# A change to a kernel

A Trainium2 kernel in raw Bass. Each change is traced through the code before it is run; then its result is given, and at the end why.

## The inputs

From the reference program:

~~~python
D_MODEL = 1024
BATCH = 1
SEQ = 1024
DEPTH = 1
D_MIX = D_MODEL
RET_HEADS = 4
RET_QK_DIM = 64
RET_V_DIM = 128
RET_QK = RET_HEADS * RET_QK_DIM
RET_WIDTH = RET_HEADS * RET_V_DIM
GDN_HEADS = 4
GDN_HEAD_DIM = 128
GDN_WIDTH = GDN_HEADS * GDN_HEAD_DIM
CONV_K = 4
CONV_CH = 3 * GDN_WIDTH
CHUNK = 128
ROPE_BASE = 10000.0
NORM_EPS = 1e-6
PEER_HEADS = 8
PEER_KEYS = 128
PEER_EXPERTS = PEER_KEYS * PEER_KEYS
PEER_QDIM = 256
PEER_HALF = PEER_QDIM // 2
PEER_TOPK = 16
PEER_BLOCK = 128
SPLITS = (RET_QK, RET_QK, RET_WIDTH, RET_WIDTH, GDN_WIDTH, GDN_WIDTH, GDN_WIDTH, GDN_WIDTH, GDN_HEADS, GDN_HEADS)
IN_COLS = sum(SPLITS)
kernel_name = 'hybrid_retention_gdn_peer'
_drawn_inputs = setup_inputs
def setup_inputs(seed: int = 0) -> dict:
    key = jax.random.key(seed)
    ks = jax.random.split(key, 16)
    f32 = jnp.float32
    def nrm(k, shape, scale):
        return jax.random.normal(k, shape, f32) * scale
    x = nrm(ks[0], (BATCH, SEQ, D_MODEL), 1.0)
    ln1_w = 1.0 + nrm(ks[1], (DEPTH, D_MODEL), 0.02)
    w_in = nrm(ks[2], (DEPTH, D_MODEL, IN_COLS), D_MODEL ** -0.5)
    ret_norm_w = 1.0 + nrm(ks[3], (DEPTH, RET_WIDTH), 0.02)
    conv_w = nrm(ks[4], (DEPTH, CONV_K, CONV_CH), CONV_K ** -0.5)
    A_log = jnp.log(jax.random.uniform(ks[5], (DEPTH, GDN_HEADS), f32, 1.0, 16.0))
    dt = jnp.exp(jax.random.uniform(ks[6], (DEPTH, GDN_HEADS), f32, np.log(1e-3), np.log(1e-1)))
    dt_bias = dt + jnp.log(-jnp.expm1(-dt))
    gdn_norm_w = 1.0 + nrm(ks[7], (DEPTH, GDN_HEAD_DIM), 0.02)
    w_out = nrm(ks[8], (DEPTH, D_MIX, D_MODEL), D_MIX ** -0.5)
    ln2_w = 1.0 + nrm(ks[9], (DEPTH, D_MODEL), 0.02)
    peer_wq = nrm(ks[10], (DEPTH, D_MODEL, PEER_HEADS * PEER_QDIM), D_MODEL ** -0.5)
    peer_keys = nrm(ks[11], (DEPTH, PEER_HEADS, 2, PEER_KEYS, PEER_HALF), PEER_HALF ** -0.5)
    peer_u = nrm(ks[12], (DEPTH, PEER_EXPERTS, D_MODEL), D_MODEL ** -0.5)
    peer_v = nrm(ks[13], (DEPTH, PEER_EXPERTS, D_MODEL), PEER_HEADS ** -0.5)
    lnf_w = 1.0 + nrm(ks[14], (D_MODEL,), 0.02)
    return {'x': x, 'ln1_w': ln1_w, 'w_in': w_in, 'ret_norm_w': ret_norm_w, 'conv_w': conv_w,
            'A_log': A_log, 'dt_bias': dt_bias, 'gdn_norm_w': gdn_norm_w, 'w_out': w_out,
            'ln2_w': ln2_w, 'peer_wq': peer_wq, 'peer_keys': peer_keys, 'peer_u': peer_u,
            'peer_v': peer_v, 'lnf_w': lnf_w}
def setup_inputs(seed=0):
    import zlib
    import numpy as np
    out = dict(_drawn_inputs(seed))
    spreads = {}
    factors = {'ret_norm_w': 43.566, 'gdn_norm_w': 40.732, 'lnf_w': 23.71, 'ln2_w': 17.854}
    for name, (base, spread) in spreads.items():
        noise = np.random.default_rng([zlib.crc32(name.encode()), seed]).standard_normal(out[name].shape)
        drawn = base * np.exp(spread * noise) if base else spread * noise
        out[name] = __import__('jax').numpy.asarray(drawn.astype(out[name].dtype))
    for name, factor in factors.items():
        out[name] = (out[name] * factor).astype(out[name].dtype)
    return out
~~~

## The kernel

This version passes the check below. Parts that the changes do not touch are left out, as marked.

~~~python
from contextlib import ExitStack
import concourse.bass as bass
import numpy as np
from concourse import mybir
ALU = mybir.AluOpType
ACT = mybir.ActivationFunctionType
AX = mybir.AxisListType.X
F32 = mybir.dt.float32
U32 = mybir.dt.uint32
P = 128
D = 1024
KT = D // P
SEQ = 1024
NCH = SEQ // P
H = 4
DV = 128
EPS = 1e-6
WB = 256
IN_BLOCKS, OUT_BLOCKS, Q_BLOCKS = 14, 4, 8
BLOCKS = IN_BLOCKS + OUT_BLOCKS + Q_BLOCKS
PH, TOPK, KEYS = 8, 16, 128
SLOTS = PH * TOPK
PAIRS = SLOTS // 2
STEPS = NCH * PAIRS
LAG = 1
RING = 10
DIAGS = 6
DOTS = 16
LEVELS = 7
LOWEST = -3.0e38
CANDS = 4 * TOPK + (TOPK - 4) * 4
# ... lines 32 to 38 stand in the diff
IN_NAMES = ("gk", "gq", "gv", "rqk", "rv", "rg", "gz")
LATE_NAMES, LATE_EVENTS = IN_NAMES[3:], ("qk_in", "vr_in", "gR_in", "gG_in")
AHEAD = {"start": (0,), "alone": (0,), "first": (0, 1), "second": ()}
def uses_of(kind):
    def projection(name, event, m=1, i=0):
# ... lines 44 to 50 stand in the diff
        if kind == "start":
            steps = {level + 1: names for level, names in steps.items()}
        return (own((f"P{i}", "inv_P", LEVELS - 1, i - 1)) + steps.get(i, [])
                + own((f"Q{i}", "inv_T", LEVELS - 1, i - 1), (f"R{i}", "inv_TT", LEVELS, i)))
    both = int(kind == "start")
    xT = projection("xT0", "hT", 2, both), projection("xT1", "hT", 2, 1)
    uses = [u for pair in zip(*xT) for u in pair]
    for i, name in ((1, "gk"), (0, "gq"), (2, "gv")):
        if i == (0 if kind == "start" else 1):
# ... lines 60 to 73 stand in the diff
    outs, h2T = own(("out0", "x2", 2, 0), ("out1", "x2", 2, 1)), own(("h2T0", "h2T", 2, both), ("h2T1", "h2T", 2, 1))
    rep = own(*[(f"rep{i}", "rep", 4, i) for i in range(4)])
    if kind == "start":
        uses += mT0 + mixed[1:] + mT1 + h2T + own(("q0a", "first_q", 1, 0), ("s0a", "first_s", 1, 0),
                                              ("q0b", "qT", 4, 0), ("s0b", "scores", 4, 0)) + rep
        for i in range(1, 4):
            uses += own((f"q{i}", "qT", 4, i), (f"s{i}", "scores", 4, i))
        return uses
    uses += mixed + mT0 + mT1 + outs + h2T
    for g in range(2):
        uses += own(*[(f"q{i}", "qT", 4, i) for i in (2 * g, 2 * g + 1)])
        uses += own(*[(f"s{i}", "scores", 4, i) for i in (2 * g, 2 * g + 1)])
    return uses + rep
KINDS = ("start", "alone", "first", "second")
USES = {kind: uses_of(kind) for kind in KINDS}
NUSES = {kind: len(USES[kind]) for kind in KINDS}
def started(per, n):
# ... lines 91 to 108 stand in the diff
def loads_of(buffer, k):
# ... lines 110 to 115 stand in the diff
        self.n, self.kind, self.pair = n, KIND[n], KIND[0:n].count("first")
        self.rows_loads = n + 1 - KIND[0:n + 1].count("second")
        self.set = int(self.kind == "second")
        self.ahead = AHEAD[self.kind]
# ... lines 120 to 131 stand in the diff
    return window(n)[1] - window(n)[0]
class Stream:
    def __init__(self, peer_turn, parts=1, known=lambda step: True):
        self.peer_turn, self.parts, self.known, self.done = peer_turn, parts, known, 0
    def __call__(self, place):
        end = min(place - 1e-6, STEPS + LAG)
        while (self.done + 1) / self.parts - 1 < end:
            if not self.known(self.done // self.parts):
                assert self.done // self.parts >= end
                break
            self.peer_turn(*(divmod(self.done, self.parts) if self.parts > 1 else (self.done,)))
            self.done += 1
def chunks(upto, route, mix):
    for n in range(-1, NCH):
        first, last = window(n)
        route(n, lambda f: upto(first + f * (last - first)))
# ... lines 148 to 156 stand in the diff
def build(nc, x, w, w_ab, keysT, uv_tab, cols, rows, head_rows, tables, rope, qdec, small, out):
    with ExitStack() as ctx:
        def sb(name, shape, dt=F32):
            return ctx.enter_context(nc.sbuf_tensor(name, [P, *shape], dt))
        def sem(name):
            return ctx.enter_context(nc.semaphore(name))
        tab = sb("tab", [TAB, P])
        ident, causal, ones = (tab[:, i, :] for i in range(3))
        level_mask = [tab[:, 3 + i, :] for i in range(LEVELS)]
        ret_decay = tab[:, 3 + LEVELS:3 + LEVELS + H, :]
# ... lines 167 to 170 left out
        lnT = sb("lnT", [2, KT])
# ... lines 172 to 178 left out
        w_ab_sb = sb("w_ab_sb", [KT, 2 * H])
        keys_sb = sb("keys_sb", [16, P])
        wbuf = [sb(f"wbuf{i}", [KT, WB]) for i in range(2)]
        acc = [sb(f"acc{i}", [D]) for i in range(2)]
        rowbuf = sb("rowbuf", [D])
        actT = sb("actT", [KT, P])
        actT_ahead = sb("actT_ahead", [KT, P])
        x_ahead = actT_ahead[:, :, :].rearrange("p k t -> p (k t)")
        qk_r = [sb(f"qk_r{i}", [2 * H, 2, 32]) for i in range(2)]
        v_r = [sb(f"v_r{i}", [H, DV]) for i in range(2)]
        gate_r = [sb(f"gate_r{i}", [H, DV]) for i in range(2)]
        gate_g = [sb(f"gate_g{i}", [H, DV]) for i in range(2)]
# ... lines 191 to 211 left out
        NT, attnT, T, TT, Pm, kbe, vb, kbT = (half(i) for i in range(8))
# ... lines 213 to 219 left out
        of_q, of_k, root = slice(64, 68), slice(68, 72), slice(72, 80)
# ... lines 221 to 224 left out
        top_v, top_if, best = piece(0, 16), piece(1, 16), piece(2, PH)
# ... lines 226 to 238 left out
        y_ps = [ctx.enter_context(nc.psum_tensor(f"y_ps{i}", [P, 512], F32)) for i in range(2)]
        per_chunk = {
            "ss1": 1, "sqrt1": 1, "rstd1": 1, "x_norm": 1, "rot": 1, "ret_qd": 1, "ret_out_ready": 1, "sqrt_ret": 1,
            "ret_mixed": 1, "conv_done": 3, "silu_conv": 3, "sq": 1, "beta_k": 1, "sp_in": 1, "exp_ab": 1,
            "ln_ab": 1, "beta_g": 1, "diff": 1, "exp_diff": 1, "small_exp": 1, "kst_scale": 1, "qd": 1,
            "kbe": 1, "T_init": 1, "gdn_ss": 1, "sqrt_gdn": 1, "mixed": 1, "ss2": 1, "sqrt2": 1, "rstd2": 1,
            "gated": PAIRS, "gelu": PAIRS, "y_sum": 2, "yss": 1, "sqrt_y": 1, "y_out": 1,
# ... lines 246 to 254 stand in the diff
        start_up, other_half = sem("start_up"), sem("other_half")
        w_loaded = [sem(f"w_loaded{i}") for i in range(2)]
        w_free = sem("w_free")
        early_loaded = [sem(f"early_loaded{i}") for i in range(RING)]
        uv_loaded = [sem(f"uv_loaded{i}") for i in range(RING)]
        u_used, v_used, diag_made = sem("u_used"), sem("v_used"), sem("diag_made")
        mix_chain, peer_chain = sem("mix_chain"), sem("peer_chain")
        late_in, rope_loaded = sem("late_in"), sem("rope_loaded")
# ... lines 263 to 273 stand in the diff
                eng.wait_ge(*event_before(name, n))
        def chosen(n, g):
            return sum(len(groups) for groups in GROUPS[0:n]) + g + 1
        def group_of(n, pair):
# ... lines 278 to 289 stand in the diff
                return wbuf[i][:, :, :], w_loaded[i]
            return uv[i][:, :, :].rearrange("p z (k c) -> p (z k) c", c=WB), early_loaded[i]
        block = ctx.enter_context(nc.Block())
        @block.sync
        def _(sp):
            sp.dma_start(rowbuf[:, :], x[0]).then_inc(x_loaded, 16)
            sp.dma_start(ident, tables[:, 0, :]).then_inc(first_in, 16)
            sp.dma_start(lnT[:, :, :], cols[:, 0:2 * KT].rearrange("p (z k) -> p z k", z=2)).then_inc(first_in, 16)
            loads = [0]
            def weights(blocks):
                for b in blocks:
                    k = loads[0]
                    loads[0] += 1
                    if earlier(k) is not None:
                        sp.wait_ge(*consumed(earlier(k)))
                    into, loaded = weight_home(k)
                    sp.dma_start(into, w[b]).then_inc(loaded, 16)
            weights(range(2))
            for dst, src in ((w_ab_sb[:, :, :], w_ab), (headsb[:, :], head_rows.partition_broadcast(P)),
                             (conv_w[:, :, :], cols[:, 2 * KT:2 * KT + 48].rearrange("p (c j) -> p c j", j=4)),
                             (tab[:, 1:, :], tables[:, 1:, :]), (normw[:, :], cols[:, 2 * KT + 48:])):
                sp.dma_start(dst, src).then_inc(const_in, 16)
            for n in range(NCH):
# ... lines 313 to 316 left out
                if c.kind == "first":
                    sp.dma_start(x_ahead, x[n + 1]).then_inc(ahead_loaded, 16)
                if c.kind != "second":
# ... lines 320 to 324 left out
                if n + 1 < NCH and KIND[n + 1] != "second":
# ... lines 326 to 328 left out
        def _(pool):
# ... lines 330 to 347 left out
        def _(pe):
            pe.wait_ge(first_in, 16 * N_FIRST)
            mm, tr = nc.tensor.matmul, nc.tensor.transpose
            def peer_turn(step):
# ... lines 352 to 359 left out
                for z in range(2):
                    for j in range(2):
                        i = 2 * s + j
                        done = mm(y_ps[z][64 * j:64 * j + 64, :], diag[:, i % DIAGS, :],
                                  uv[i % RING][:, 1, 512 * z:512 * z + 512], start=(s % PAIRS == 0),
                                  stop=(s % PAIRS == PAIRS - 1), skip_group_check=True)
                done.then_inc(v_used, 1)
            upto = Stream(peer_turn)
            used, blk = [0], [0]
            def take(n, name):
                u = used[0]
                assert ALL_USES[u][:2] == (n, name), (ALL_USES[u], n, name)
                used[0] += 1
                if u >= BANKS:
                    of, _, taken, _, i, ahead = ALL_USES[u - BANKS]
                    pe.wait_ge(*event(taken, of + ahead, i))
                return bank[u % BANKS]
            def given(ins):
                ins.then_inc(full, 1)
# ... lines 379 to 383 left out
            def weight_block():
                k = blk[0]
                blk[0] += 1
                at_, loaded = weight_home(k)
                pe.wait_ge(loaded, 16 * loads_of(BUFFER[k], k))
                return at_
            def project(n, name, product, sources, between):
                banks = [take(n, name + "+" * a) for a in range(len(sources))]
                for half_ in range(2):
                    wb = weight_block()
                    for b, src in zip(banks, sources):
# ... lines 395 to 397 left out
                        elif src is sources[-1]:
                            last.then_inc(w_free, 1)
# ... lines 400 to 405 left out
            def cols_product(b, half_, wb, src):
                for i in range(2):
                    o = P * (2 * half_ + i)
                    for k in range(KT):
                        last = mm(b[:, o:o + P], wb[:, k, P * i:P * i + P], src[:, k, :],
                                  start=(k == 0), stop=(k == KT - 1))
                return last
            def by_head(n, name, lhs, rhs):
                b = take(n, name)
                for h in range(H):
                    last = mm(b[:, P * h:P * h + P], lhs[:, h, :], rhs[:, h, :], start=True, stop=True)
                given(last)
            def all_rows(n, name, rhs):
                given(mm(take(n, name)[:, :], ones, rhs.rearrange("p h t -> p (h t)"), start=True, stop=True))
            def late_products():
                for i in range(4):
                    if i >= 2:
                        pe.wait_ge(*event(LATE_EVENTS[i - 2], 0))
                    for half_ in range(2):
                        wb = weight_block()
                        for k in range(KT):
                            last = mm(y_ps[i % 2][:, WB * half_:WB * half_ + WB], actT[:, k, :], wb[:, k, :],
                                      start=(k == 0), stop=(k == KT - 1))
                            if k == KT - 1:
                                last.then_inc(late_made if half_ else w_free, 1)
                            yield
                blocks = []
                for i in range(4):
                    if i % 2 == 0:
                        pe.wait_ge(*event(LATE_EVENTS[2 + i // 2], 0))
                    if i == 0:
                        pe.wait_ge(*event("mT", 0, 0))
                    blocks.append(weight_block())
                    for k in range(KT // 2):
                        out_product(blocks, i, k)
                        yield
                pe.wait_ge(*event("mT", 0, 1))
                for i in range(4):
                    for k in range(KT // 2, KT):
                        last = out_product(blocks, i, k)
                        if k == KT - 1:
                            last.then_inc(late_made if i % 2 else w_free, 1)
                        yield
# ... lines 449 to 454 stand in the diff
                for i, t in enumerate(tiles):
                    last = mm(b[:, P * i:P * i + P], qT[:, t, :], keys_sb[:, t, :], start=True, stop=True)
                given(last)
            def sub_scores(n, which):
                for j in which:
                    pe.wait_ge(*event("qT", n, j))
# ... lines 461 to 469 stand in the diff
                    for j in range(2):
                        if n == 0 and j == 1:
                            pe.wait_ge(other_half, 1)
                        transposes(n, f"xT{j}" + "+" * a,
                                   lambda i: rows_in[:, P * (4 * j + i):P * (4 * j + i) + P], 4)
                def gate_product(a, src):
                    b = take(n, "ab" + "+" * a)
# ... lines 477 to 489 stand in the diff
                for name in names:
                    project(n, name, cols_product if name in ("gq", "gk", "gv") else rows_product, projected, between)
                    if n == 0 and name == "gk":
                        pe.wait_ge(const_in, 16 * N_CONST)
                        gate_product(0, actT)
# ... lines 495 to 506 stand in the diff
                given(mm(take(n, "gc")[:, 0:H], causal, st[:, 20:24], start=True, stop=True))
                all_rows(n, "gc_row", T[:, :, :])
                pe.wait_ge(*event("sq", n))
                b = take(n, "ss")
                for i in range(2 * H):
                    last = mm(b[:, i:i + 1], norms[:, i, :], ones[:, 0:1], start=True, stop=True)
                given(last)
# ... lines 514 to 520 left out
                transposes(n, "vT", lambda i: conv[:, 8 + i, :], 4)
                turn()
                pe.wait_ge(*event("kbT", n))
                by_head(n, "kk", conv[:, 4:8, :], kbT)
# ... lines 525 to 530 left out
                def ret_scores():
                    pe.wait_ge(*event("ret_qd", n))
                    b = take(n, "ret_s")
                    for h in range(H):
                        last = mm(b[:, P * h:P * h + P], retT[:, 2 + h // 2, :], ret_qz[:, h, :], start=True, stop=True)
                    given(last)
                def ret_out():
                    pe.wait_ge(*event("ret_s", n))
                    pe.wait_ge(*event("vr_in", n))
                    follows(pe, "ret_state", n)
                    b = take(n, "ret_out")
                    for h in range(H):
                        last = mm(b[:, P * h:P * h + P], ret_s[:, h, :], v_r[c.set][:, h, :], start=True, stop=(n == 0))
# ... lines 544 to 558 left out
                for i in range(1, LEVELS):
                    pe.wait_ge(*(event("inv_TT", n, 0) if i == 1 else event("inv_T", n, i - 2)))
# ... lines 561 to 565 left out
                    pe.wait_ge(*event("inv_TT", n, i - 1))
# ... lines 567 to 571 left out
                if n == 0:
                    pe.wait_ge(*event("ret_mixed", n))
                    mixed_transposes(0)
                pe.wait_ge(*event("inv_TT", n, LEVELS - 1))
# ... lines 576 to 600 left out
                pe.wait_ge(*event("mixed", n))
# ... lines 602 to 607 left out
                else:
                    pe.wait_ge(*event("ret_mixed", n))
# ... lines 610 to 652 left out
            def route(n, at):
                if n == 0:
                    rest_of_queries(at)
                elif n > 0:
                    steps = iter(range(1, 5))
# ... lines 658 to 669 left out
        def _(act):
            A = nc.scalar.activation
            def peer_turn(step):
                if step < STEPS:
# ... lines 674 to 676 left out
                    for j in range(2):
                        made = A(gated[:, step % 2, j, :], stack, ACT.Copy, scale=gate[n % 2][:, j, pair:pair + 1])
                    made.then_inc(S["gated"], 1)
                    act.wait_ge(u_used, 2 * step + 2)
                    d0 = 2 * step % DOTS
                    A(gelu[:, step % 2, :], dots[:, d0:d0 + 2], ACT.Gelu).then_inc(S["gelu"], 1)
# ... lines 683 to 686 left out
                    for j in range(2):
                        made = A(diag[:, (2 * step + j) % DIAGS, :], gated[:, step % 2, j, :], ACT.Copy,
                                 scale=gelu[:, step % 2, j:j + 1])
                    made.then_inc(diag_made, 1)
                if step % PAIRS == LAG and step > LAG:
                    finish(step // PAIRS - 1)
            def finish(n):
                act.wait_ge(*event("y_sum", n, 1))
                A(h2[n % 2][:, 0, :], acc[n % 2][:, :], ACT.Square, accum_out=st[:, 60:61]).then_inc(S["yss"], 1)
                act.wait_ge(*event("yss", n))
                A(st[:, 59:60], st[:, 60:61], ACT.Sqrt, bias=eps_col[:, 0:1], scale=1.0 / D).then_inc(S["sqrt_y"], 1)
                act.wait_ge(*event("y_out", n))
                act.dma_start(out[n], acc[n % 2][:, :]).then_inc(y_stored, 16)
            upto = Stream(peer_turn)
            def heads(ap):
                return ap[:, :].rearrange("p (h t) -> p h t", t=P)
            def put(name, use, dst, c, f=ACT.Copy, **kw):
                A(dst, heads(filled(act, use, c)), f, **kw).then_inc(S[name], 1)
            def columns(name, use, dst, scale, c):
                b = filled(act, use, c)
                for i in range(4):
                    last = A(dst(i), b[:, P * i:P * i + P], ACT.Copy, scale=scale(i))
                last.then_inc(S[name], 1)
            def inputs(c, at):
                n, ahead = c.n, c.ahead
                at(0.14)
                if n == 0:
                    act.wait_ge(start_up, 3)
                    A(st[:, 84:85], eps_col[:, 0:1], ACT.Sqrt)
                mine = slice(0, D // 2 if n == 0 else D)
                junk = actT[:, :, :].rearrange("p k t -> p (k t)")
                for a in ahead:
# ... lines 719 to 721 left out
                    else:
                        act.wait_ge(x_loaded, 16 * c.rows_loads)
                    A(junk, x_ahead if a else rowbuf[:, :], ACT.Square, accum_out=st[:, 61 * a:61 * a + 1]
                      ).then_inc(S["ss1"], 1)
                for a in ahead:
# ... lines 727 to 733 stand in the diff
                    A(rows_in[:, mine], rows_in[:, mine], ACT.Copy, scale=st[:, 61 * a + 2:61 * a + 3]
# ... lines 735 to 741 stand in the diff
                        columns("hT", f"xT{j}" + "+" * a, lambda i: (actT_ahead if a else actT)[:, 4 * j + i, :],
                                lambda i: lnT[:, 0, 4 * j + i:4 * j + i + 1], c)
                if n == 0:
                    for dst, src in ((ret_qdec[:, :, :], qdec), (smalls[:, :], small),
                                     (keys_sb[:, :, :], keysT), (lnf_row[:, :], rows.partition_broadcast(P))):
                        act.dma_start(dst, src).then_inc(late_in, 16)
                    act.wait_ge(const_in, 16 * N_CONST)
                    A(exp_a[:, :], a_log, ACT.Exp).then_inc(start_up, 1)
                def gates_in():
                    for a in ahead:
                        A(ab[a][:, :, :].rearrange("p a h -> p (a h)"), filled(act, "ab" + "+" * a, c)[:, 0:2 * H], ACT.Copy
                          ).then_inc(S["ab_in"], 1)
                at(first + 0.02)
                if n > 0:
                    gates_in()
                done = [0]
                def take_in(name, use, sets, f=ACT.Copy):
# ... lines 759 to 765 stand in the diff
                    take_in(f"conv_in{j}", use, [x_[:, 4 * j:4 * j + 4, 3:P + 3] for x_ in conv_in])
                    if n == 0 and use == "gk":
                        gates_in()
                        softplus(c)
                if c.kind == "start":
                    return
                follows(act, "ret_qd", n)
# ... lines 773 to 778 stand in the diff
                take_in("gG_in", "gz", [x_[:, :, :] for x_ in gate_g], ACT.Silu)
            def late_in_(i):
                into = (qk_r[0][:, :, :, :].rearrange("p (a h) z d -> p a (h z d)", a=4), v_r[0][:, :, :],
                        gate_r[0][:, :, :], gate_g[0][:, :, :])[i]
                act.wait_ge(late_made, i + 1)
                A(into, heads(y_ps[i % 2]), ACT.Copy if i < 2 else ACT.Silu).then_inc(S[LATE_EVENTS[i]], 1)
            def softplus(c):
                act.wait_ge(*event("ab_in", c.n))
                act.wait_ge(*event("sp_in", c.n))
                A(st[:, 8:12], st[:, 4:8], ACT.Exp)
                A(st[:, 12:16], ab[c.set][:, 1, :], ACT.Exp, scale=-1.0).then_inc(S["exp_ab"], 1)
                act.wait_ge(*event("exp_ab", c.n))
# ... lines 791 to 796 stand in the diff
                def roots():
                    b = filled(act, "ss", c)
                    A(st[:, root][:, 0:H], b[:, 0:H], ACT.Sqrt, bias=eps_col[:, 1:2], scale=float(DV))
                    A(st[:, root][:, H:2 * H], b[:, H:2 * H], ACT.Sqrt, bias=eps_col[:, 0:1]).then_inc(S["norm_in"], 1)
                def decays():
                    act.wait_ge(*event("diff", n))
                    A(cmask[:, :, :], cmask[:, :, :], ACT.Exp)
                    A(st[:, 36:44], st[:, 44:52], ACT.Exp).then_inc(S["exp_diff"], 1)
                    put("E", "gc_row", expg[:, :, :], c, ACT.Exp)
# ... lines 806 to 812 left out
                A(norms[:, :, :], conv[:, 0:8, :], ACT.Square).then_inc(S["sq"], 1)
# ... lines 814 to 824 left out
                turn()
                turn()
                turn()
                if n == 0:
                    late_in_(0)
# ... lines 830 to 840 stand in the diff
                    turn()
                def mixed_in(j):
                    columns("mT", f"mT{j}", lambda i: (actT if n > 0 else actT_ahead)[:, 4 * j + i, :],
                            lambda i: normw[:, H * j + i * (1 - j):H * j + i * (1 - j) + 1], c)
                if n == 0:
                    mixed_in(0)
                if n > 0:
                    put("wT", "wT", wT[:, :, :], c, scale=-1.0)
                if n == 0:
                    late_in_(3)
                turn()
                put("vnew", "vnew", vnew[:, :, :], c)
                if n == 0:
                    A(st[:, 84:85], eps_col[:, 0:1], ACT.Sqrt)
                turn()
                b = filled(act, "gdn_out", c)
                for h in range(H):
                    last = A(qdT[:, h, :], b[:, P * h:P * h + P], ACT.Square, scale=st[:, of_q][:, h:h + 1],
# ... lines 859 to 861 left out
                A(st[:, 32:36], st[:, 52:56], ACT.Sqrt, bias=eps_col[:, 0:1], scale=1.0 / DV).then_inc(S["sqrt_gdn"], 1)
# ... lines 863 to 871 left out
                for j in range(2 if n > 0 else 1):
                    columns("h2T", f"h2T{j}", lambda i: actT[:, 4 * j + i, :],
# ... lines 874 to 876 left out
                A(rowbuf[:, :], acc[n % 2][:, :], ACT.Square, accum_out=st[:, 0:1]).then_inc(S["ss2"], 1)
                act.wait_ge(*event("ss2", n))
                A(st[:, 1:2], st[:, 0:1], ACT.Sqrt, bias=eps_col[:, 0:1], scale=1.0 / D).then_inc(S["sqrt2"], 1)
# ... lines 880 to 884 left out
                if n == 0:
                    two(c, "first_q", "q0a", qT[:, 0:2, :])
# ... lines 887 to 897 left out
            def two(c, name, use, dst, scale=1.0):
                A(dst, heads(filled(act, use, c))[:, 0:2, :], ACT.Copy, scale=scale).then_inc(S[name], 1)
# ... lines 900 to 906 left out
            def gates(n, g):
                act.wait_ge(gate_in, chosen(n, g))
                some = slice(*GROUPS[n][g])
                A(best[:, some, :], best[:, some, :], ACT.Exp).then_inc(gate_exp, 1)
            def route(n, move):
                waiting = [((a + 0.8 * (z - a)) / PH, g) for g, (a, z) in enumerate(GROUPS[n])] if n > 0 else []
                if n == 0:
                    waiting = [(0.22, 1), (0.45, 2), (0.90, 3)]
                def at(f):
                    while waiting and waiting[0][0] <= f:
                        place, g = waiting.pop(0)
                        move(place)
                        gates(n, g)
                    move(f)
# ... lines 921 to 948 left out
        def _(dve):
# ... lines 950 to 983 left out
            upto = Stream(peer_turn, 2, lambda step: step >= STEPS or step < chosen_pairs[0])
# ... lines 985 to 988 left out
            def heads(ap):
                return ap[:, :].rearrange("p (h t) -> p h t", t=P)
# ... lines 991 to 999 left out
            def mix(c, turn):
# ... lines 1001 to 1007 left out
                def convolve(part):
                    dve.wait_ge(*event(f"conv_in{part}", n))
                    for j in range(4):
                        for i in range(4 * part, 4 * part + 4):
                            src, dst = conv_in[c.set][:, i, j:j + P], conv[:, i, :]
# ... lines 1013 to 1031 left out
                def log_decays():
                    link(V.tensor_copy(st[:, 44:48], filled(dve, "gc", c)[:, 0:H]))
                    V.tensor_copy(st[:, 3:4], st[:, 44:45]).then_inc(S["gc_in"], 1)
# ... lines 1035 to 1038 left out
                    V.tensor_tensor(st[:, 48:52], heads(b)[:, :, P - 1], st[:, 44:48], ALU.subtract).then_inc(S["diff"], 1)
# ... lines 1040 to 1048 left out
                dve.wait_ge(*event("norm_in", n))
# ... lines 1050 to 1063 left out
                V.tensor_tensor(kbe[:, :, :], heads(b), by_head(st[:, 36:40]), ALU.mult).then_inc(S["kbe"], 1)
                V.tensor_tensor(kst[:, :, :], heads(b), by_head(st[:, 40:44]), ALU.mult).then_inc(S["kst"], 1)
                V.tensor_tensor(vb[:, :, :], heads(filled(dve, "vT", c)), by_head(st[:, 24:28]), ALU.mult
                                ).then_inc(S["vb"], 1)
                turn()
                V.tensor_tensor(NT[:, :, :], heads(filled(dve, "kk", c)), cmask[:, :, :], ALU.mult).then_inc(S["NT"], 1)
                dve.wait_ge(*event("NT", n))
# ... lines 1071 to 1074 left out
                dve.wait_ge(*event("E", n))
# ... lines 1076 to 1081 left out
                def ret_rotations():
# ... lines 1083 to 1086 left out
                    q1, q2 = qk_r[c.set][:, :, 0, :], qk_r[c.set][:, :, 1, :]
# ... lines 1088 to 1125 left out
                def ret_group_norm():
# ... lines 1127 to 1134 left out
                    dve.wait_ge(*event("gR_in", n))
                    V.tensor_tensor(rowbuf[:, 0:512], ret_s[:, :, :].rearrange("p h d -> p (h d)"),
                                    gate_r[c.set][:, :, :].rearrange("p h d -> p (h d)"), ALU.mult
                                    ).then_inc(S["ret_mixed"], 1)
# ... lines 1139 to 1143 left out
                V.tensor_copy(T[:, :, :], heads(filled(dve, "T1", c))).then_inc(S["inv_TT"], 1)
                turn()
                for i in range(1, LEVELS):
# ... lines 1147 to 1153 left out
                    V.tensor_tensor(TT[:, :, :], TT[:, :, :], heads(filled(dve, f"R{i}", c)), ALU.subtract
                                    ).then_inc(S["inv_TT"], 1)
# ... lines 1156 to 1164 left out
                dve.wait_ge(*event("gG_in", n))
# ... lines 1166 to 1172 left out
                V.tensor_copy(st[:, 3:4], st[:, 28:29]).then_inc(S["mixed"], 1)
# ... lines 1174 to 1177 left out
                for j in range(2):
                    turn()
                    turn()
                    if n == 0:
                        dve.wait_ge(late_made, 5 + j)
                        made = y_ps[j]
                    else:
                        made = filled(dve, f"out{j}", c)
                    V.tensor_tensor(x2[:, 512 * j:512 * j + 512], made[:, :],
# ... lines 1187 to 1198 left out
                for _ in range(3):
                    turn()
            def route(n, at):
                ahead = Chunk(n + 1).ahead if n + 1 < NCH else ()
                def reciprocals():
                    for a in ahead:
                        dve.wait_ge(*event("sqrt1", n + 1 + a))
                        V.reciprocal(st[:, 61 * a + 2:61 * a + 3], st[:, 61 * a + 1:61 * a + 2]).then_inc(S["rstd1"], 1)
                if n < 0:
                    reciprocals()
                    other = slice(D // 2, D)
                    dve.wait_ge(*event("rstd1", 0))
                    V.tensor_scalar(rowbuf[:, other], rowbuf[:, other], st[:, 2:3], None, ALU.mult).then_inc(other_half, 1)
                    dve.wait_ge(first_in, 16 * N_FIRST)
# ... lines 1213 to 1219 stand in the diff
                    before, here = costs[0] - cost, costs[0]
                    at(here / (2 * costs[1]))
                    if before < early * 2 * costs[1] <= here:
                        reciprocals()
                def top16(tiles, src, vals, index, cost):
                    for o in (0, 8):
                        for t in tiles:
                            last = V.max(vals(t)[:, o:o + 8], src(t))
                        link(last)
                        piece(cost)
                        for t in tiles:
                            last = V.max_index(index(t)[:, o:o + 8], vals(t)[:, o:o + 8], src(t))
                        if o == 0:
                            for t in tiles[:len(tiles) // 2]:
                                V.match_replace(src(t), vals(t)[:, 0:8], src(t), LOWEST)
                            piece(1.5 * cost)
                            for t in tiles[len(tiles) // 2:]:
                                last = V.match_replace(src(t), vals(t)[:, 0:8], src(t), LOWEST)
                        link(last)
                        piece(cost if o else 0.7 * cost)
                for g, (a, z) in enumerate(GROUPS[n]):
# ... lines 1241 to 1246 left out
                    halves, mine, here4 = slice(2 * a, 2 * z), slice(TOPK * a, TOPK * z), slice(52, 52 + nh)
# ... lines 1248 to 1251 left out
                    heads4 = slice(a, z)
# ... lines 1253 to 1276 left out
                    for part in range(2):
# ... lines 1278 to 1280 left out
                        index = top_if[:, halves, :].rearrange("p (h z) k -> p h z k", z=2)[:, :, part, :]
# ... lines 1282 to 1287 left out
                    for q, j, into, of in quarters:
                        places = [sel[of, part, mine].rearrange("p (s q) -> p q s", q=2)[:, q, :] for part in range(2)]
# ... lines 1290 to 1323 left out
    of = np.array([[2 * j + p // 64 for j in range(2)] for p in range(P)])
# ... lines 1325 to 1358 left out
~~~

## The check

Each version is built for the chip and then run in the instruction-level simulator with its race detector on. The run must end, and the outputs must be finite and agree with the reference within bounds. A version can fail by a data race, a semaphore race, a deadlock, NaN or inf, wrong values, a read of memory that it has not written, or a refusal by the build. The simulator fills memory that was never written with NaN and refuses most reads of bytes that still belong to an earlier tile.

## Change 1, to the kernel above

~~~diff
--- before.py
+++ after.py
@@ -32,7 +32,7 @@
 TAB = 1 + 1 + 1 + LEVELS + H
 BANKS = 6
 KIND = ["start", "alone"] + ["first", "second"] * ((NCH - 2) // 2)
-GROUPS = [[(0, 1), (1, 2), (2, 4), (4, PH)] if n == 0 else [(0, 2), (2, 4), (4, PH)] if n < 3 else [(0, 3), (3, PH)]
+GROUPS = [[(0, 1), (1, 2), (2, 4), (4, PH)] if n == 0 else [(0, 2), (2, 4), (4, PH)] if n in (1, 2, 4, 6, 7) else [(0, 3), (3, PH)]
           for n in range(NCH)]
 EARLY = ["w0", "w1"] + [f"uv{i}" for i in (8, 9, 0, 1, 2, 3, 4, 5, 6, 7)]
 BUFFER = [EARLY[k % len(EARLY)] for k in range(BLOCKS)]
@@ -44,7 +44,12 @@
         ahead = AHEAD[kind]
         return [(name + "+" * a, event, m, i, a) for a in ahead]
     def own(*uses):
-        return [(*u, 0) for u in uses]
+        return [(*u, 0)[0:5] for u in uses]
+    def gates(name):
+        if kind != "first" or name is None:
+            return []
+        half_in, whole_in = {"r": ("gR_half", "gR_in"), "g": ("gG_half", "gG_in")}["r" if name[0] == "r" else "g"]
+        return [(name, half_in, 1, 0)] if name[2] == "0" else [(name, whole_in, 1, 0, 1)]
     def level(i):
         steps = {1: own(("retT", "retT", 1, 0)), 2: own(("ret_s", "ret_s", 1, 0)),
                  3: own(("ret_out", "ret_norm", 1, 0), ("ret_kv", "ret_state", 1, 0))}
@@ -60,14 +65,14 @@
             uses += projection("ab", "ab_in")
         uses += projection(name, f"conv_in{i}")
     if kind != "start":
-        for name, event in zip(LATE_NAMES, LATE_EVENTS):
+        for name, event in zip(LATE_NAMES[0:2 if kind == "first" else 4], LATE_EVENTS):
             uses += projection(name, event)
     uses += own(("gc", "gc_in", 1, 0), ("gc_row", "E", 1, 0), ("ss", "norm_in", 1, 0),
                 ("kT", "kst", 1, 0), ("qk", "attn", 1, 0), ("beta_row", "kbT", 1, 0),
-                ("vT", "vb", 1, 0), ("kk", "NT", 1, 0),
-                ("T1", "inv_TT", LEVELS, 0))
+                ("vT", "vb", 1, 0), ("kk", "NT", 1, 0), *gates("rg0"),
+                ("T1", "inv_TT", LEVELS, 0), *gates("rg1"))
     for i in range(1, LEVELS):
-        uses += level(i)
+        uses += level(i) + own(*gates({1: "gz0", 2: "gz1"}.get(i)))
     mixed = own(("wT", "wT", 1, 0), ("vnew", "vnew", 1, 0), ("gdn_out", "gdn_norm", 1, 0),
                 ("gdn_kv", "gdn_state", 1, 0))
     mT0, mT1 = own(("mT0", "mT", 2, 0)), own(("mT1", "mT", 2, 1))
@@ -91,18 +96,28 @@
     return sum(per[KIND[m]] for m in range(n))
 ALL_USES = [(n, *u) for n in range(NCH) for u in USES[KIND[n]]]
 PLACE = {(n, u[0]): started(NUSES, n) + i for n in range(NCH) for i, u in enumerate(USES[KIND[n]])}
+GATE_USES = ("rg0", "rg1", "gz0", "gz1")
+IN_TURN = {use: i for i, use in enumerate(use for use in PLACE if use[1] not in GATE_USES)}
 def last_fills():
     places = []
     for n, kind in enumerate(KIND):
         if kind == "start":
-            places += [None if name in LATE_NAMES else PLACE[n, name] for name in IN_NAMES] + [None, None]
-            places += [PLACE[n, name] for name in ("q0b", "q1", "q2", "q3")]
+            places += [None if name in LATE_NAMES else (n, name) for name in IN_NAMES] + [None, None]
+            places += [(n, name) for name in ("q0b", "q1", "q2", "q3")]
             continue
         if kind != "second":
-            places += [PLACE[n, name + "+" * (kind == "first")] for name in IN_NAMES]
-        places += [PLACE[n, name] for name in ("out0", "out1", "q0", "q1", "q2", "q3")]
+            places += [(n, name + "+" * (kind == "first")) for name in IN_NAMES[0:5]]
+            places += [(n, name + "1" * (kind == "first")) for name in IN_NAMES[5:7]]
+        places += [(n, name) for name in ("out0", "out1", "q0", "q1", "q2", "q3")]
     return places
-LAST_FILL = last_fills()
+def even_fills():
+    places = []
+    for n, kind in enumerate(KIND):
+        if kind != "second":
+            places += [None] * 5 + [(n, name + "0") if kind == "first" else None for name in IN_NAMES[5:7]]
+        places += [None] * 6
+    return places
+LAST_FILL, EVEN_FILL = last_fills(), even_fills()
 BUFFER += [f"w{k % 2}" for k in range(BLOCKS, 2 * len(LAST_FILL))]
 def earlier(k):
     return max((i for i in range(k) if BUFFER[i] == BUFFER[k]), default=None)
@@ -110,6 +125,7 @@
     return sum(b == buffer for b in BUFFER[0:k + 1])
 LAST_EARLY = {i: max((k for k, b in enumerate(BUFFER) if b == f"uv{i}"), default=None) for i in range(RING)}
 FILL = {4: 4, 5: 2, 7: 8, 8: 2, **{mark: 4 for mark in range(9, 21)}, 21: 3, 22: 3, 23: 10}
+GATE_FILL = {mark: 8 for mark in range(6, 14)}
 FIRST_Q = IN_BLOCKS + OUT_BLOCKS
 class Chunk:
     def __init__(self, n):
@@ -120,12 +136,13 @@
 PIECES = ([2, 2.3, 1.7, 1, 1.6, 1.2, 2, 1.5]
           + [1.2, 0.8, 0.7, 0.8, 1.3, 0.8, 1.2, 0.8, 0.7, 0.8, 0.5, 0.8] + [0.6, 0.8, 1.4, 0.6]
           + [1.15, 1.15, 1.15, 1.15] + [0.8, 0.8] + [1.15, 1.15, 1.15, 1.15])
-WINDOW = {"first": (16, 14), "second": (12, 8), None: (12, 8)}
+GATED = [p + 0.75 * (i in GATE_FILL) for i, p in enumerate(PIECES)]
+WINDOW = {"first": (20, 14), "second": (10, 11), None: (10, 10)}
 def window(n):
     if n < 0:
         return -1, -1
     if n < 3:
-        return ((-3, 22), (55, 83), (118, 138))[n]
+        return ((-3, 22), (55, 82), (119, 140))[n]
     before, after = WINDOW[KIND[n + 1] if n + 1 < NCH else None]
     return PAIRS * n - before, PAIRS * n + after
 def length(n):
@@ -148,9 +165,10 @@
         upto(last)
         if n + 1 < NCH:
             span, mark = window(n + 1)[0] - last, [0]
+            pieces = GATED if KIND[n + 1] == "first" else PIECES
             def turn():
                 mark[0] += 1
-                upto(last + span * sum(PIECES[0:mark[0]]) / sum(PIECES))
+                upto(last + span * sum(pieces[0:mark[0]]) / sum(pieces))
             mix(Chunk(n + 1), turn)
             assert mark[0] == len(PIECES), (n, mark)
     upto(STEPS + LAG)
@@ -246,9 +264,9 @@
         }
         for _, e, m, _, _ in USES["start"] + USES["alone"]:
             per_chunk[e] = m
-        S = {e: sem(e) for e in per_chunk}
+        S = {e: sem(e) for e in (*per_chunk, "gR_half", "gG_half")}
         gate_in, gate_exp, routed, weighed = sem("gate_in"), sem("gate_exp"), sem("routed"), sem("weighed")
-        full = sem("bank_full")
+        full, gates_made = sem("bank_full"), sem("gates_made")
         late_made = sem("late_made")
         ahead_loaded, x2_loaded = sem("ahead_loaded"), sem("x2_loaded")
         const_in, x_loaded, y_stored = sem("const_in"), sem("x_loaded"), sem("y_stored")
@@ -263,11 +281,17 @@
         N_FIRST, N_CONST, N_LATE = 2, 5, 4
         first_in = sem("first_in")
         def event(name, n, i=0):
+            if name in ("gR_half", "gG_half"):
+                return S[name], KIND[0:n].count("first") + 1
             return S[name], n * per_chunk[name] + i + 1 - (name == "wT")
         def event_before(name, n):
             return S[name], n * per_chunk[name]
+        def fill_of(n, name):
+            if name in GATE_USES:
+                return gates_made, 4 * KIND[0:n].count("first") + GATE_USES.index(name) + 1
+            return full, IN_TURN[n, name] + 1
         def filled(eng, name, c):
-            eng.wait_ge(full, PLACE[c.n, name] + 1)
+            eng.wait_ge(*fill_of(c.n, name))
             return bank[PLACE[c.n, name] % BANKS]
         def follows(eng, name, n):
             if n > 0:
@@ -278,12 +302,14 @@
             return next((g for g, (a, _) in enumerate(GROUPS[n]) if a * TOPK // 2 == pair), None)
         def consumed(k):
             if k == FIRST_Q:
-                return full, PLACE[0, "q0a"] + 1
+                return fill_of(0, "q0a")
+            if k % 2 == 0 and EVEN_FILL[k // 2] is not None:
+                return fill_of(*EVEN_FILL[k // 2])
             if k % 2 == 0:
-                return w_free, k // 2 + 1 - (k > FIRST_Q)
+                return w_free, EVEN_FILL[0:k // 2 + 1].count(None) - (k > FIRST_Q)
             if LAST_FILL[k // 2] is None:
                 return late_made, k // 2 - 2
-            return full, LAST_FILL[k // 2] + 1
+            return fill_of(*LAST_FILL[k // 2])
         def weight_home(k):
             i = int(BUFFER[k][-1])
             if BUFFER[k][0] == "w":
@@ -449,6 +475,17 @@
             def out_product(blocks, i, k):
                 return mm(y_ps[i // 2][:, WB * (i % 2):WB * (i % 2) + WB], actT_ahead[:, k, :], blocks[i][:, k, :],
                           start=(k == 0 and i % 2 == 0), stop=(k == KT - 1), skip_group_check=True)
+            def gates_late(c):
+                n = c.n
+                for name in ("rg0", "rg1", "gz0", "gz1"):
+                    b = take(n, name)
+                    wb = weight_block()
+                    for a, src in enumerate((actT, actT_ahead)):
+                        for k in range(KT):
+                            last = mm(b[:, WB * a:WB * a + WB], src[:, k, :], wb[:, k, :], start=(k == 0), stop=(k == KT - 1))
+                            if k == KT - 1 and a:
+                                last.then_inc(gates_made, 1)
+                            yield
             late = late_products()
             def scores_of(n, name, tiles):
                 b = take(n, name)
@@ -461,9 +498,10 @@
                     scores_of(n, f"s{j}", range(4 * j, 4 * j + 4))
             def inputs(c, at):
                 n = c.n
-                names = IN_NAMES[0:3] if c.kind == "start" else IN_NAMES
+                names = IN_NAMES[0:{"start": 3, "first": 5}.get(c.kind, 7)]
                 projected = [actT, actT_ahead][0:len(c.ahead)]
-                at(0.22 if n < 2 else 0.26)
+                early = 0 if n < 2 else 7 / length(n - 1)
+                at(early or 0.22)
                 for a in c.ahead:
                     pe.wait_ge(*event("x_norm", n + a))
                     rows_in = x_ahead if a else rowbuf
@@ -477,13 +515,13 @@
                     for k in range(KT):
                         last = mm(b[:, 0:2 * H], src[:, k, :], w_ab_sb[:, k, :], start=(k == 0), stop=(k == KT - 1))
                     given(last)
-                first = 0.25 if n < 2 else 0.29
+                first = 0.25 if n < 2 else 8 / length(n - 1)
                 at(first)
                 for a, src in zip(c.ahead, projected):
                     pe.wait_ge(*event("hT", n + a, 1))
                     if n > 0:
                         gate_product(a, src)
-                products, done = 14 * len(projected), [0]
+                products, done = 2 * len(names) * len(projected), [0]
                 def between():
                     done[0] += 1
                     at(first + (1 - first) * done[0] / products)
@@ -495,12 +533,16 @@
             def mix(c, dealt):
                 n = c.n
                 marks = [0]
+                of_gates = gates_late(c)
                 def turn():
                     dealt()
                     marks[0] += 1
                     if n == 0:
                         for _ in range(FILL.get(marks[0], 0)):
                             next(late)
+                    if c.kind == "first":
+                        for _ in range(GATE_FILL.get(marks[0], 0)):
+                            next(of_gates)
                 turn()
                 turn()
                 pe.wait_ge(*event("beta_g", n))
@@ -727,7 +769,7 @@
                     act.wait_ge(*event("ss1", n + a))
                     A(st[:, 61 * a + 1:61 * a + 2], st[:, 61 * a:61 * a + 1], ACT.Sqrt, bias=eps_col[:, 0:1], scale=1.0 / D
                       ).then_inc(S["sqrt1"], 1)
-                at(0.20 if n < 2 else 0.24)
+                at(0.20 if n < 2 else 6.3 / length(n - 1))
                 for a in ahead:
                     rows_in = x_ahead if a else rowbuf[:, :]
                     act.wait_ge(*event("rstd1", n + a))
@@ -735,7 +777,7 @@
                       ).then_inc(S["x_norm"], 1)
                 if n == 0:
                     act.wait_ge(first_in, 16 * N_FIRST)
-                first = 0.25 if n < 2 else 0.29
+                first = 0.25 if n < 2 else 8 / length(n - 1)
                 at(first - 0.02)
                 for a in ahead:
                     for j in range(2 if n > 0 else 1):
@@ -759,7 +801,7 @@
                     done[0] += 1
                     for a in ahead:
                         ready = done[0] - (0.25 if len(ahead) > 1 and a == 0 else 0)
-                        at(first + (1 - first) * min(1, (ready + 0.15) / 7))
+                        at(first + (1 - first) * min(1, (ready + 0.15) / (5 if c.kind == "first" else 7)))
                         put(name, use + "+" * a, sets[a], c, f)
                 follows(act, "conv_done", n)
                 for j, use in ((1, "gk"), (0, "gq"), (2, "gv")):
@@ -773,6 +815,8 @@
                 take_in("qk_in", "rqk", [x_[:, :, :, :].rearrange("p (a h) z d -> p a (h z d)", a=4) for x_ in qk_r])
                 follows(act, "ret_state", n)
                 take_in("vr_in", "rv", [x_[:, :, :] for x_ in v_r])
+                if c.kind == "first":
+                    return
                 follows(act, "ret_mixed", n)
                 take_in("gR_in", "rg", [x_[:, :, :] for x_ in gate_r], ACT.Silu)
                 follows(act, "mixed", n)
@@ -791,6 +835,13 @@
                 A(st[:, 16:20], st[:, 8:12], ACT.Ln, bias=1.0).then_inc(S["ln_ab"], 1)
             def mix(c, turn):
                 n = c.n
+                def gates_block(name, into, signal):
+                    b = filled(act, name, c)
+                    half_ = slice(2 * int(name[2]), 2 * int(name[2]) + 2)
+                    for a in c.ahead:
+                        made = A(into[a][:, half_, :], heads(b)[:, 2 * a:2 * a + 2, :], ACT.Silu)
+                        if a or signal[3:] == "in":
+                            made.then_inc(S[signal], 1)
                 def conv_silu(j, place):
                     act.wait_ge(*event("conv_done", n, place))
                     A(conv[:, 4 * j:4 * j + 4, :], conv[:, 4 * j:4 * j + 4, :], ACT.Silu).then_inc(S["silu_conv"], 1)
@@ -830,11 +881,21 @@
                 turn()
                 later = int(n == 0)
                 for i in range(1, LEVELS):
+                    if c.kind == "first" and i == 1:
+                        follows(act, "ret_mixed", n)
+                        gates_block("rg0", gate_r, "gR_half")
                     if i == 1 + later:
                         put("retT", "retT", retT[:, :, :], c)
                     if n == 0 and i in (3, 5):
                         late_in_(i // 2)
                     turn()
+                    if c.kind == "first" and i == 1:
+                        gates_block("rg1", gate_r, "gR_in")
+                    if c.kind == "first" and i == 2:
+                        follows(act, "mixed", n)
+                        gates_block("gz0", gate_g, "gG_half")
+                    if c.kind == "first" and i == 3:
+                        gates_block("gz1", gate_g, "gG_in")
                     if i == 3 + later:
                         act.wait_ge(*event("ret_out_ready", n))
                         A(st[:, 28:32], mv[:, :, 1], ACT.Sqrt, bias=eps_col[:, 0:1]).then_inc(S["sqrt_ret"], 1)
@@ -1213,7 +1274,7 @@
                     half_columns(0, "xT1", "hT")
                     return
                 costs, some = [0, 37.9], [0]
-                early = 0.22 if n > 0 else 0.37
+                early = 5.9 / length(n) if n > 0 else 0.37
                 def piece(cost):
                     cost *= len(some) / 4
                     costs[0] += cost
~~~

### Trace

1. Hunks in order.
- GROUPS: three groups for n in 1, 2, 4, 6, 7; n=3 and 5 keep two.
- `own` slices to five fields; `gates` adds uses rg0, rg1, gz0, gz1 for kind "first" (n=2, 4, 6) only. "first" loses the rg and gz projections.
- IN_TURN numbers the non-gate uses. LAST_FILL holds (n, name); EVEN_FILL is new.
- GATE_FILL gives marks 6 to 13 eight matmuls each. GATED, WINDOW and `window` move.
- Semaphores gR_half, gG_half, gates_made are new; `event`, `fill_of`, `filled`, `consumed` follow.
- PE: `gates_late`, `inputs` fractions, `turn`. ACT: fractions, early return, `gates_block` writing gate_r and gate_g. DVE: `early`.

2. Tuple widths. `(*u, 0)[0:5]` turns a four-field use into five with ahead=0, and leaves ("rg1","gR_in",1,0,1) at five with ahead=1. `for _, e, m, _, _ in USES["start"] + USES["alone"]` unpacks five. The half events are not in those kinds, but S names them and `event` returns for them before touching per_chunk. For i above 2, `.get(i)` is None and `gates` returns []. This closes.

3. Does the generator run dry? Four names × 2 sources × 8 k = 64 yields; eight marks × 8 = 64. rg0 runs in marks 6 and 7, rg1 in 8 and 9, gz0 in 10 and 11, gz1 in 12 and 13. No StopIteration.

4. Do the takes meet ALL_USES order? The list reads kk, rg0, T1, rg1, then level 1 (P1, retT, Q1, R1), gz0, level 2, gz1. PIECES has eight entries before twelve level entries, and ACT shows two turns in each of six levels, so level 1 owns marks 9 and 10 and level 2 owns 11 and 12. gz0 at mark 10 then follows R1 if the second turn ends the level, and gz1 at mark 12 follows R2. The PE lines with the exact turns near kk, T1 and R are left out; the layout agrees with the list as far as the printed pieces go.

5. Full counts. Ordinary fills do `ins.then_inc(full, 1)`; gates do `last.then_inc(gates_made, 1)`. IN_TURN skips the four gate names, so a fill finishing while rg1 is half done still has the right count. For n=2, gates_made must be 1 to 4; for n=4, 5 to 8: `4 * KIND[0:n].count("first") + index + 1`. Banks still use PLACE, as `take` does with `bank[u % BANKS]`. Agreed.

6. Matmul groups. The columns a=0 (0:256) end at k=7 before a=1 begins with start. The Trainium skill says the first matmul of a group clears bits over the bank, not data, so the first half survives. Output is 256 fp32 columns of a 512-column bank. P1 and others in between use other banks. Legal.

7. Bank reuse. Six uses after rg0: T1, rg1, P1, retT, Q1, R1. So R1 waits gR_half, P2 waits rg1's gR_in, P3 waits gG_half, and P4 waits gz1's gG_in.
- gR_half at n=2: count of "first" is 0, value 1. `if a or signal[3:] == "in"` increments only at a=1, after both reads. Right.
- gR_in for rg1: ahead=1 gives event("gR_in", 3) = 4. Chunks 0 and 1 gave 2, and a=0, a=1 add two: 4. Right.

8. Is there a cycle between ACT and PE? ACT at i=1 reads rg0 before retT; PE finishes rg0 at mark 7, before retT. ACT reads rg1 after mark 9, where PE ends it; P2 comes after PE mark 10. ACT reads gz0 after mark 11 and gz1 after mark 13, with P3 after 12 and P4 after 14. `follows(act, "ret_mixed", n)` and `follows(act, "mixed", n)` need only chunk n-1, whose mix is over. No printed cycle.

9. Weights. The entries per kind: start 13, alone 13, first 5+2+6=13, second 6; EVEN_FILL matches. For rg0, even k, EVEN_FILL gives rg0's gates_made; for rg1, LAST_FILL gives rg1's. w_free no longer rises for those halves, and `EVEN_FILL[0:k // 2 + 1].count(None)` drops exactly them. The first "first" block is k=52, even, so rg0 and gz0 use w0, rg1 and gz1 use w1. gz0's load waits rg0 (mark 7), gz1's waits rg1 (mark 9). Each finishes before its successor is needed.

10. Does the queue of SP now stall something? The fourteen input weights cannot all be issued until rg1 is done at mark 9 of the mix. A load queued behind them and needed before mark 9, such as rope for the rotations behind retT, would close a cycle. Those SP lines are left out, so the place of the rope load is not established. This remains the main uncertainty.

11. Do actT and actT_ahead still hold the normalised inputs at marks 6 to 13? The writers of actT shown in `mix` are mT and h2T, after the level loop; `columns` waits a later PE fill, and ACT has itself waited gz1's gates_made. x_ahead aliases actT_ahead; its next load, at loop n+2, follows all weight waits for the pair up to near its end, which lie on later PE fills. The Trainium skill says matmuls start and complete in program order, so these cover the gate reads.

12. gate_r and gate_g. rg0 writes heads 0:2 and rg1 heads 2:4 of both sets; `heads(b)[:, 2 * a:2 * a + 2, :]` selects the source's 256 columns. DVE waits `event("gR_in", n)` = n+1, raised by a=0 of rg1, after rg0's writes on ACT; the Trainium skill gives ScalarE a strict FIFO queue. The prior readers, chunk n-1, are covered by the `follows` lines. Nothing is unordered.

13. Schedule fractions. For n=2, length(1)=27: PE 0.259 and 0.296, ACT 0.233, DVE 0.2185. For n=4, length(3)=34: 0.206, 0.235, 0.185, 0.1735. ACT's sqrt1 is ahead of DVE's reciprocal in each. Group 0 at n=4 ends about step 256-10+21/4, or 251, before 256; group 1 ends near 256.5, before 272. At n=7, 443 precedes 448. n=3: 172+34·3/8 = 184.75, before 192. `Stream`'s assert is met by these estimates. Where PE takes the rep uses in `route` is left out, so that order is not checked.

14. Forecast. No printed line yields a fault: counts, banks and reuse all agree. The riskiest new access is the late read of actT and actT_ahead; for actT it is closed by ACT waiting gz1's gates_made before mT. Remaining risk is a deadlock or a builder assert through unprinted SP or PE lines. A pass is expected.

Verdict before the run: it passes the check (chance of passing: 75 in 100).

### Result

The version passed the check. It also gave the right result on a Trainium2 chip.

## Why change 1 passed

A near version failed with a data race:

~~~text
RaceCondition: Single-core race (core 0)
WRITE(wbuf0) without proper synchronization with prior op READ(wbuf0) which is PE instruction #1742, but this WRITE is only synchronized with PE instructions through #1733. The current op is SDMA packets on HWDGE queue of SP (qSPDynamicHW) engines 0,1,2,3,4,5,6,7,8,9,10,11,12,13,14,15 (#80 on engine 0).
Prior Instruction I-6681 :  PE Matmult out=[dt.float32@bank2_set:[[512, 128], [1, 256]]] in=[dt.float32@wbuf0_set+1280:[[2048, 128], [1, 256]], dt.float32@actT_set+640:[[1024, 128], [1, 128]]] start_tensor_calc=False stop_tensor_calc=False tile_size=(128, 128) tile_position=(0, 0) 
[cut]
~~~

From that version to this one (the hunks that bear on the fault; 7 others are left out):

~~~diff
--- before.py
+++ after.py
@@ -98,15 +97,17 @@
 ALL_USES = [(n, *u) for n in range(NCH) for u in USES[KIND[n]]]
 PLACE = {(n, u[0]): started(NUSES, n) + i for n in range(NCH) for i, u in enumerate(USES[KIND[n]])}
+GATE_USES = ("rg0", "rg1", "gz0", "gz1")
+IN_TURN = {use: i for i, use in enumerate(use for use in PLACE if use[1] not in GATE_USES)}
 def last_fills():
     places = []
     for n, kind in enumerate(KIND):
         if kind == "start":
-            places += [None if name in LATE_NAMES else PLACE[n, name] for name in IN_NAMES] + [None, None]
-            places += [PLACE[n, name] for name in ("q0b", "q1", "q2", "q3")]
+            places += [None if name in LATE_NAMES else (n, name) for name in IN_NAMES] + [None, None]
+            places += [(n, name) for name in ("q0b", "q1", "q2", "q3")]
             continue
         if kind != "second":
-            places += [PLACE[n, name + "+" * (kind == "first")] for name in IN_NAMES[0:5]]
-            places += [PLACE[n, name + "1" * (kind == "first")] for name in IN_NAMES[5:7]]
-        places += [PLACE[n, name] for name in ("out0", "out1", "q0", "q1", "q2", "q3")]
+            places += [(n, name + "+" * (kind == "first")) for name in IN_NAMES[0:5]]
+            places += [(n, name + "1" * (kind == "first")) for name in IN_NAMES[5:7]]
+        places += [(n, name) for name in ("out0", "out1", "q0", "q1", "q2", "q3")]
     return places
 def even_fills():
@@ -114,5 +115,5 @@
     for n, kind in enumerate(KIND):
         if kind != "second":
-            places += [None] * 5 + [PLACE[n, name + "0"] if kind == "first" else None for name in IN_NAMES[5:7]]
+            places += [None] * 5 + [(n, name + "0") if kind == "first" else None for name in IN_NAMES[5:7]]
         places += [None] * 6
     return places
@@ -266,5 +267,5 @@
         S = {e: sem(e) for e in (*per_chunk, "gR_half", "gG_half")}
         gate_in, gate_exp, routed, weighed = sem("gate_in"), sem("gate_exp"), sem("routed"), sem("weighed")
-        full = sem("bank_full")
+        full, gates_made = sem("bank_full"), sem("gates_made")
         late_made = sem("late_made")
         ahead_loaded, x2_loaded = sem("ahead_loaded"), sem("x2_loaded")
@@ -286,6 +287,10 @@
         def event_before(name, n):
             return S[name], n * per_chunk[name]
+        def fill_of(n, name):
+            if name in GATE_USES:
+                return gates_made, 4 * KIND[0:n].count("first") + GATE_USES.index(name) + 1
+            return full, IN_TURN[n, name] + 1
         def filled(eng, name, c):
-            eng.wait_ge(full, PLACE[c.n, name] + 1)
+            eng.wait_ge(*fill_of(c.n, name))
             return bank[PLACE[c.n, name] % BANKS]
         def follows(eng, name, n):
@@ -298,12 +303,12 @@
         def consumed(k):
             if k == FIRST_Q:
-                return full, PLACE[0, "q0a"] + 1
+                return fill_of(0, "q0a")
             if k % 2 == 0 and EVEN_FILL[k // 2] is not None:
-                return full, EVEN_FILL[k // 2] + 1
+                return fill_of(*EVEN_FILL[k // 2])
             if k % 2 == 0:
                 return w_free, EVEN_FILL[0:k // 2 + 1].count(None) - (k > FIRST_Q)
             if LAST_FILL[k // 2] is None:
                 return late_made, k // 2 - 2
-            return full, LAST_FILL[k // 2] + 1
+            return fill_of(*LAST_FILL[k // 2])
         def weight_home(k):
             i = int(BUFFER[k][-1])
@@ -480,5 +485,5 @@
                             last = mm(b[:, WB * a:WB * a + WB], src[:, k, :], wb[:, k, :], start=(k == 0), stop=(k == KT - 1))
                             if k == KT - 1 and a:
-                                given(last)
+                                last.then_inc(gates_made, 1)
                             yield
             late = late_products()
~~~

The easiest break is the count on `full`. A gate's sixteen matmuls are spread over turns, so ordinary fills finish, and raise `full`, between the gate's `take` and its last matmul.

In the near version gates also did `given(last)`, and `consumed` waited `full` for `EVEN_FILL[k // 2] + 1`, a number from the order of takes. A later-taken fill that finishes first supplies the missing increment, so SP's load passes early. The message shows the outcome, not the count: the write to wbuf0 is ordered with PE only through #1733, while #1742 still reads it. That matmul is at k=5 (1280 = 5·256, 640 = 5·128), source actT, with neither start nor stop. It is likely the middle of an even gate block; the message does not name the use.

Here `last.then_inc(gates_made, 1)` counts gates alone, in their own order, and `IN_TURN` drops them from `full`. `fill_of` gives SP and the readers the matching count. For rg0 of chunk 2, `gates_made` reaches 1 only at its sixteenth matmul. The Trainium skill says matmuls start and complete in program order, so that increment covers all its reads. The rule that a counting wait names a fill only if fills finish in the numbered order comes from the code; the message shows the breach. The late reads of actT are a second risk, closed by `gates_block("gz1", gate_g, "gG_in")` before the mT writes.

The trace in hindsight. The forecast was right. Step 5 decided it: separate counts, with `IN_TURN` leaving the gates out. Step 9 carried this to the weight loads, rg0 at k=62 and rg1 at k=63.

The result settles step 10's doubt about a rope load queued behind the weights, as far as a deadlock goes. It also settles the `Stream` assert and the order of the rep uses in step 13. Steps 4, 10, 11 and 13 rested partly on left-out lines: the PE turns around kk and R, the SP loop around its x_ahead load, and the rep takes.

To carry over. When a matmul group is spread across other fills that share one counting semaphore, check that increments occur in the order by which the waits are numbered; otherwise number the waits in the order of the increments, or give the spread group its own count, for its readers and for the reload of its weight buffer.
